# A change to a kernel

A Trainium2 kernel in raw Bass. Each change is traced through the code before it is run; then its result is given, and at the end why.

## The inputs

From the reference program:

~~~python
D_MODEL = 1024
BATCH = 1
SEQ = 128
DEPTH = 2
DEC_BATCH = 1
DEC_SEQ = 512
PAST_LEN = 128
GRID_W = 64
N_EVEN = (DEPTH + 1) // 2
N_ODD = DEPTH // 2
EPS = 1e-6
H_MLA = 8
Q_RANK = 256
KV_RANK = 128
MLA_NOPE = 64
ROPE_DIM = 32
MLA_QK = MLA_NOPE + ROPE_DIM
MLA_V = 64
ROPE_BASE = 10000.0
Q_BLOCK = 128
H_RET = 4
RET_DK = 64
RET_DV = 128
RET_CHUNK = 128
EVEN_IN = Q_RANK + KV_RANK + ROPE_DIM + 2 * H_RET * RET_DK + 2 * H_RET * RET_DV
EVEN_MIX = H_MLA * MLA_V + H_RET * RET_DV
CONV_DIM = 1024
CONV_W = 31
N_GROUPS = 4
EXP_PER_GROUP = 8
N_EXPERTS = N_GROUPS * EXP_PER_GROUP
TOP_K = 2
D_EXPERT = 256
EXPERT_BLOCK = 128
kernel_name = 'hybrid_mla_retention_conformer_hmoe_dit_step'
~~~

The reference program's inputs, by name, type and shape:

~~~text
x_prompt: float32 [1, 128, 1024]
x_sample: float32 [1, 512, 1024]
cache_mla_ckv: float32 [1, 1, 128, 128]
cache_mla_krope: float32 [1, 1, 128, 32]
state_retention: float32 [1, 1, 2, 4, 64, 128]
c: float32 [1, 1024]
c_ctx: float32 [1024]
ada_w: float32 [2, 1024, 6144]
ada_b: float32 [2, 6144]
norm_mix: float32 [2, 1024]
norm_ffn: float32 [2, 1024]
ev_w_in: float32 [1, 1024, 1952]
ev_q_a_norm: float32 [1, 256]
ev_w_q_up: float32 [1, 256, 768]
ev_kv_a_norm: float32 [1, 128]
ev_w_kv_up: float32 [1, 128, 1024]
ev_q_norm: float32 [1, 96]
ev_k_norm: float32 [1, 96]
ev_ret_decay: float32 [1, 2, 4]
ev_ret_gn: float32 [1, 512]
ev_w_out: float32 [1, 1024, 1024]
od_w_in: float32 [1, 1024, 2048]
od_dw: float32 [1, 31, 1024]
od_dw_b: float32 [1, 1024]
od_ln_g: float32 [1, 1024]
od_ln_b: float32 [1, 1024]
od_w_out: float32 [1, 1024, 1024]
moe_w_group: float32 [2, 1024, 4]
moe_b_group: float32 [2, 4]
moe_w_expert: float32 [2, 1024, 32]
moe_b_expert: float32 [2, 32]
moe_w_up: float32 [2, 32, 1024, 512]
moe_w_down: float32 [2, 32, 256, 1024]
~~~

## The kernel

This version passes the check below. Parts that the changes do not touch are left out, as marked.

~~~python
from contextlib import ExitStack
import concourse.bass as bass
from concourse import mybir
F32 = mybir.dt.float32
I32 = mybir.dt.int32
U32 = mybir.dt.uint32
ALU = mybir.AluOpType
ACT = mybir.ActivationFunctionType
AX = mybir.AxisListType
P = 128
D = 1024
KD = D // P
SAMPLE, CONTEXT = 512, 128
T = SAMPLE + CONTEXT
NT = T // P
ST = SAMPLE // P
PAST = 128
GRID_W = 64
EPS = 1e-6
HEADS, NOPE, ROPE, VD = 8, 64, 32, 64
QK = NOPE + ROPE
QRANK, KVRANK = 256, 128
RH, RK, RV = 4, 64, 128
EVEN_IN = QRANK + KVRANK + ROPE + 2 * RH * RK + 2 * RH * RV
Z_KR = QRANK + KVRANK
Z_RQ = Z_KR + ROPE
Z_RK = Z_RQ + RH * RK
Z_RV = Z_RK + RH * RK
Z_RG = Z_RV + RH * RV
CONV = 1024
TAPS = 31
HALO = TAPS // 2
PADW = HALO + SAMPLE + HALO + CONTEXT + HALO
SPAN = SAMPLE + HALO + CONTEXT
CTX0 = SAMPLE + HALO
GROUPS, PER, EXPERTS, TOPK, FF = 4, 8, 32, 2, 256
ROUTE = GROUPS + EXPERTS
ROWS = T * TOPK
RT = ROWS // P
BLK = 64
MAXBLK = (T + BLK - 1) // BLK
ALLBLK = ROWS // BLK + EXPERTS
SLOT = 2048
SLOTS = 9
PER_EXPERT = 3
MORE = 9
PLACES = ((3, 4, 5), (9, 10, 11), (12, 13, 14), (6, 7, 8), (0, 1, 2), (15, 16, 17))
NPLACE = len(PLACES)
NB = ALLBLK + 2
HALFROW = D // 2
C_ID, C_ONE, C_TRI = 0, P, 2 * P
D_A1, D_U, D_A2, D_L = 0, P, 2 * P, 3 * P
C_COS = 3 * P
C_SIN = C_COS + ST * 16
C_POS = C_SIN + ST * 16
C_PRI4 = C_POS + 4
C_PRI8 = C_PRI4 + 4
C_THR = C_PRI8 + 8
C_EPS = C_THR + MAXBLK - 1
C_IOTA = C_EPS + 1
C_VAL = C_IOTA + BLK
C_HALF = C_VAL + 2 * NT
C_W = C_HALF + 1
V_ADAB, V_COND, V_NMIX = 0, 96, 112
V_NFFN, V_DWB, V_LNG, V_LNB, V_GN, V_QA = 0, 16, 24, 32, 40, 44
V_ROWS = (128, 46, 128, TAPS * 8 - 128)
A_H = 0
A_QT = 0
A_Z = 5120
A_KT = A_Z + NT * EVEN_IN
A_V = A_KT + 6144
ARENA = A_V + 3072
A_BLK = 0
A_XROW = 1024
# ... lines 75 to 80 stand in the diff
A_U = 5120
A_CV = A_U + KD * PADW
A_DG = A_CV + KD * SPAN
PE_TAPS = 5
LAST_TAPS = 16
A_CB = A_DG + 2 * PE_TAPS * P
A_DL = A_CB + SPAN
SEG = T // 2
HALF = (SPAN + 1) // 2
LATE_TAPS = 5
assert A_LAND + LAND * HALFROW <= A_SLOT and A_HTOK + NT * D <= ARENA and A_DL + LAST_TAPS * P <= ARENA
assert 2 * NT * NB <= NT * (ROUTE + 9 * PER)
def ada(n):
    return "ada%d" % (n // 24), n % 24
Z_ORDER = (2, 3, 4, 5, 1, 6, 7, 0)
Z_TILES = 8 * NT
RET0 = 4 * NT
FRONT_SLOTS = 7
def ada_beside(i):
    g, r = 1 + i // 8, i % 8
    return [] if r == 0 else [8 * g + r - 1] if r < 7 else [8 * g + 6, 8 * g + 7]
def weight_plan():
    plan = [("ada0", j) for j in range(8)]
    for n, c in enumerate(Z_ORDER):
        plan += [("ev_in", c)] + [ada(m) for i in range(NT * n, NT * n + NT) for m in ada_beside(i)]
    plan += [("q_up", 0), ("kv_up", 0)]
    plan += [("ev_out", j) for j in range(4)]
    plan += [("expert0", i) for i in range(PER_EXPERT * EXPERTS)]
    plan += [("od_in", j) for j in range(8)]
    plan += [("od_out", j) for j in range(4)]
    plan += [("expert1", i) for i in range(PER_EXPERT * EXPERTS)]
    return plan
def slot_of(plan):
    out, n, cycle = [], 4, FRONT_SLOTS
    for kind, j in plan:
        if kind.startswith("expert"):
            out.append(PLACES[j // PER_EXPERT % NPLACE][j % PER_EXPERT])
            n, cycle = 0, SLOTS
        else:
            out.append(n % cycle)
            n += 1
    return out
def build(nc, io):
    f = io
    ctx = ExitStack()
    with ctx:
        def sb(name, shape, dt=F32):
            return ctx.enter_context(nc.sbuf_tensor(name, shape, dt))
        def sem(name):
            return ctx.enter_context(nc.semaphore(name))
        xT = sb("xT", [P, KD, T])
        arena = sb("arena", [P, ARENA])
        ring = sb("ring", [P, SLOTS, SLOT])
        cst = sb("cst", [P, C_W])
        vrow = arena[:, A_V:A_V + 4 * P].rearrange("p (g n) -> p g n", g=4)
        vecT = sb("vecT", [P, 4, P])
        scT = sb("scT", [P, KD, 32])
        modT = sb("modT", [P, 2, 48, 2])
        modA = sb("modA", [P, 4, KD, 2])
        wr = sb("wr", [P, KD, ROUTE])
        rb = sb("rb", [P, 2, ROUTE])
        kvg = sb("kvg", [P, KVRANK])
        qkg = sb("qkg", [P, 2, QK])
        gcol = sb("gcol", [P, 2])
        dec = sb("dec", [P, 2 * RH])
        decw = sb("decw", [P, 3, 2 * RH])
        edge = sb("edge", [P, 6, RH])
        cache_cT = sb("cache_cT", [P, P])
        ss = sb("ss", [P, 2, 16])
        stat = sb("stat", [P, RH, 6])
        mv = sb("mv", [P, RH, 2])
        rmv = sb("rmv", [P, RH])
        nmx = sb("nmx", [P, 2])
        cmx = sb("cmx", [P, 2, 4])
        den = sb("den", [P, 2])
        rden = sb("rden", [P, 2])
        r1 = sb("r1", [P, 12, NT])
# ... lines 158 to 164 stand in the diff
        spare = sb("spare", [1, 2], I32)
        tick = sb("tick", [P, 4])
        PS = ctx.enter_context(nc.psum_tensor("PS", [P, 8, 512], F32))
        h_rows = nc.dram_tensor("h_rows", (2 * T, HALFROW), F32).ap()
        y_rows = nc.dram_tensor("y_rows", (2 * ROWS, HALFROW), F32).ap()
        ident = cst[:, C_ID:C_ID + P]
        ones = cst[:, C_ONE:C_ONE + P]
        tri = cst[:, C_TRI:C_TRI + P]
        eps = cst[:, C_EPS:C_EPS + 1]
        hT = arena[:, A_H:A_H + KD * T].rearrange("p (k t) -> p k t", k=KD)
        z = arena[:, A_Z:A_Z + NT * EVEN_IN].rearrange("p (t n) -> p t n", t=NT)
        xtok = arena[:, A_Z:A_Z + NT * D].rearrange("p (t n) -> p t n", t=NT)
        A_K = A_KT
        states = arena[:, A_K:A_K + ST * 512].rearrange("p (t h n) -> p t h n", t=ST, h=RH)
        upd = arena[:, A_K + 2048:A_K + 2048 + NT * 512].rearrange("p (t h n) -> p t h n", t=NT, h=RH)
        def four(off):
            return arena[:, off:off + 4 * P].rearrange("p (h n) -> p h n", h=4)
        rqkT = [four(A_K + 4608), four(A_K + 5120)]
        qfbT = [four(A_K + 5632), four(A_V)]
        kfb = arena[:, A_V:A_V + 512].rearrange("p (h n) -> p h n", h=RH)
        qfb = arena[:, A_V + 512:A_V + 1024].rearrange("p (h n) -> p h n", h=RH)
        rsc = [four(A_V + 1024), four(A_V + 2048)]
        onrm = z[:, :, Z_RQ:Z_RQ + RH * RV]
        mtmp = arena[:, A_V + 1024:A_V + 2048].rearrange("p (a n) -> p a n", a=8)
        dist = arena[:, A_V + 2048:A_V + 2560]
        mask = arena[:, A_V + 2560:A_V + 3072].rearrange("p (h n) -> p h n", h=RH)
        qT = arena[0:QK, A_QT:A_QT + HEADS * T].rearrange("p (h t) -> p h t", h=HEADS)
        kT = arena[0:QK, A_KT:A_KT + HEADS * 768].rearrange("p (h t) -> p h t", h=HEADS)
        vS = arena[:, A_V:A_V + 3072].rearrange("p (j h n) -> p j h n", j=6, h=HEADS)
        front = ring[:, FRONT_SLOTS:SLOTS, :].rearrange("p s n -> p (s n)")
        cT = front[:, 0:3 * NT * P].rearrange("p (t j n) -> p t j n", t=NT, j=3)
        mrow = front[:, 1920:2432]
        rope = front[:, 2432:2944].rearrange("p (a t n) -> p a t n", a=4, t=ST)
        krr = front[:, 2944:3136].rearrange("p (t n) -> p t n", t=NT + 1)
        diag = front[:, 3136:3776].rearrange("p (t n) -> p t n", t=NT)
        rope1 = front[:, 3136:3392].rearrange("p (h n) -> p h n", h=HEADS)
        rope2 = front[:, 3392:3648].rearrange("p (h n) -> p h n", h=HEADS)
        hs = front[:, 3776:3824].rearrange("p (b a n) -> p b a n", b=3, a=2)
        krb = front[:, 3824:3840]
        krt = front[:, 3840:3936].rearrange("p (a n) -> p a n", a=3)
        prob = [z[:, :, 0:P], z[:, :, P:2 * P]]
        probT = [z[:, :, Z_RQ:Z_RQ + 512], z[:, :, Z_RQ + 512:Z_RQ + 1024]]
        oret = z[:, :, Z_RG:Z_RG + 512]
        oT = arena[:, A_QT:A_QT + KD * T].rearrange("p (k t) -> p k t", k=KD)
        htok = arena[:, A_HTOK:A_HTOK + NT * D].rearrange("p (t n) -> p t n", t=NT)
        ygat = arena[:, A_YG:A_YG + 2 * NT * D].rearrange("p (t c n) -> p t c n", t=NT, c=2)
        xrow = arena[:, A_XROW:A_XROW + HALFROW]
        xblk = arena[:, A_BLK:A_BLK + 512].rearrange("p (k n) -> p k n", k=KD)
        gsil = arena[:, A_BLK + 512:A_BLK + 640]
        gact = arena[:, A_BLK + 640:A_BLK + 768]
        hblk = arena[:, A_BLK + 768:A_BLK + 896].rearrange("p (i n) -> p i n", i=2)
        land = [arena[:, A_LAND + r * HALFROW:A_LAND + (r + 1) * HALFROW] for r in range(LAND)]
        yblk = [arena[:, A_YBLK + r * HALFROW:A_YBLK + (r + 1) * HALFROW] for r in range(LAND)]
        def slot(s):
            if s < SLOTS:
                return ring[:, s, :]
            return arena[:, A_SLOT + (s - SLOTS) * SLOT:A_SLOT + (s - SLOTS + 1) * SLOT]
        upad = arena[:, A_U:A_U + KD * PADW].rearrange("p (k t) -> p k t", k=KD)
        cv = arena[:, A_CV:A_CV + KD * SPAN].rearrange("p (k t) -> p k t", k=KD)
        cv2 = arena[:, 0:KD * SPAN].rearrange("p (k t) -> p k t", k=KD)
        tapd = arena[:, A_DG:A_DG + 2 * PE_TAPS * P].rearrange("p (b w n) -> p b w n", b=2, w=PE_TAPS)
        cache_in = sb("cache_in", [P, KVRANK + ROPE])
        cvn = arena[:, 0:KD * T].rearrange("p (k t) -> p k t", k=KD)
        cvb = arena[:, A_CB:A_CB + SPAN]
        tapl = arena[:, A_DL:A_DL + LAST_TAPS * P].rearrange("p (w n) -> p w n", w=LAST_TAPS)
        scratch = sb("scratch", [P, 3 * HEADS * QK])
        qkraw = scratch[:, :].rearrange("p (b n) -> p b n", b=3)
        qksq = z[:, 0, Z_RQ:Z_RQ + HEADS * QK]
        octx = scratch[:, 0:4 * P].rearrange("p (k t) -> p k t", k=4)
        cell = [0]
        def cells(*shape):
            n = 1
            for x in shape:
                n *= x
            cell[0] += n
            assert cell[0] <= 3 * HEADS * QK
            names = " ".join("abc"[:len(shape)])
            return scratch[:, cell[0] - n:cell[0]].rearrange(
                f"p ({names}) -> p {names}", **dict(zip("abc", shape))) if len(shape) > 1 \
                else scratch[:, cell[0] - n:cell[0]]
# ... lines 245 to 256 left out
        gather_at = cells(NB).bitcast(U32)
        scatter_at = cells(NB).bitcast(U32)
# ... lines 259 to 266 left out
        def ev(name):
            if name not in S:
                S[name] = sem(name)
            return S[name]
# ... lines 271 to 335 left out
        def _(sp):
# ... lines 337 to 353 left out
            def expert_done(e):
                blocks = sp.value_load(tab[0:1, bass.ds(e, 1)], min_val=1, max_val=MAXBLK)
                before = sp.value_load(tab[0:1, bass.ds(e + EXPERTS, 1)], min_val=0, max_val=ALLBLK)
# ... lines 357 to 381 left out
            def load_part(l, e, j, s):
                if j < 2:
                    src = f["moe_w_up"][l, bass.ds(e, 1), 512 * j:512 * j + 512, :] \
                        .rearrange("e (k p) n -> p (e k) n", p=P)
                    sp.dma_start(slot(s).rearrange("p (k n) -> p k n", k=4), src).then_inc(ring_full[s], 16)
                else:
                    src = f["moe_w_down"][l, bass.ds(e, 1), :, :].rearrange("e (k p) n -> p (e k) n", p=P)
# ... lines 389 to 436 left out
        def _(pe):
# ... lines 438 to 727 left out
            def moe(l):
# ... lines 729 to 784 left out
                def up(n, p, laps):
# ... lines 786 to 788 left out
                    for k in range(KD):
                        if k % 4 == 0:
                            pe.wait_ge(ring_full[s[k // 4]], laps(PER_EXPERT * p + k // 4))
# ... lines 792 to 802 left out
                def down(n, p, laps):
                    s = PLACES[p]
                    w = slot(s[2]).rearrange("p (k n) -> p k n", k=2)
                    pe.wait_ge(ring_full[s[2]], laps(PER_EXPERT * p + 2))
                    pe.wait_ge(ev(f"hblk_c{l}"), n + 1)
                    pe.wait_ge(ev(f"yblk_c{l}"), n + 1)
# ... lines 809 to 813 left out
                def expert(e, p, laps, next_laps):
                    blocks = pe.value_load(tab[0:1, bass.ds(e, 1)], min_val=1, max_val=MAXBLK)
                    before = pe.value_load(tab[0:1, bass.ds(e + EXPERTS, 1)], min_val=0, max_val=ALLBLK)
                    with pe.If(blocks > 1):
                        with pe.Fori(1, blocks) as b:
                            turn(before + b - 1)
                            up(before + b, p, laps)
                            down(before + b - 1, p, laps)
# ... lines 822 to 825 left out
                    down(end - 1, p, laps)
# ... lines 827 to 879 left out
            def ln_sums(src, k, b, name, count):
                pe.wait_ge(ev(name), count)
# ... lines 882 to 908 left out
        def _(act):
# ... lines 910 to 1144 left out
            def moe(l):
# ... lines 1146 to 1158 left out
                act.wait_ge(ev(f"yblk_c{l}"), 1)
                after4 = act.value_load(tab[0:1, 2 * EXPERTS + 1:2 * EXPERTS + 2], min_val=EXPERTS - LAND - 1,
# ... lines 1161 to 1166 left out
                def take_first(n):
                    act.wait_ge(ev(f"down_mm{l}"), n + 2)
                    act.activation(yblk[n], PS[:, 2, :], ACT.Copy).then_inc(ev(f"yblk_c{l}"), 1)
                def take_block(j):
                    act.wait_ge(ev(f"down_mm{l}"), j + (LAND + 2))
                    act.wait_ge(ev(f"y_free{l}"), j + 1)
                    act.activation(arena[:, bass.ds(A_YBLK + (j & (LAND - 1)) * HALFROW, HALFROW)], PS[:, 2, :],
                                   ACT.Copy).then_inc(ev(f"yblk_c{l}"), 1)
                gate_half(0)
                for n in range(LAND):
                    gate_half(n + 1)
                    take_first(n)
                with act.Fori(0, after4) as j:
                    gate_half(j + (LAND + 1))
# ... lines 1181 to 1183 left out
                act.activation(tick[:, 2:3], eps, ACT.Copy).then_inc(ev(f"yblk_c{l}"), LAND - 1)
# ... lines 1185 to 1223 left out
        def _(dve):
# ... lines 1225 to 1492 left out
            def moe(l):
# ... lines 1494 to 1582 left out
                dve.scalar_tensor_tensor(out=tab[0:1, 2 * EXPERTS + 1:2 * EXPERTS + 2], scalar=float(-LAND - 1), **total) \
                    .then_inc(ev("tab"), 1)
                link(dve.scalar_tensor_tensor(out=spare[0:1, 0:1], scalar=float(LAND - 1), **total))
# ... lines 1586 to 1595 left out
                dve.tensor_copy(scatter_at[:, :], where[:, 0:NB])
                link(dve.tensor_scalar(where[:, NB:2 * NB], where[:, 0:NB], float(ROWS), -float(ROWS),
                                       ALU.is_ge, ALU.mult))
                tt(gather_at[:, :], where[:, 0:NB], where[:, NB:2 * NB], ALU.add).then_inc(ev("gating"), 1)
                dve.wait_ge(ev("tab"), 5 * l + 5)
                for name in ("act", "up_mm", "h_t", "down_mm", "yblk_c", "xblk_c"):
# ... lines 1602 to 1604 left out
                def take_landed(n):
                    dve.wait_ge(ev(f"landed{l}"), n + 1)
                    src = land[n] if isinstance(n, int) else \
                        arena[:, bass.ds(A_LAND + (n & (LAND - 1)) * HALFROW, HALFROW)]
# ... lines 1609 to 1700 left out
        def _(pool):
# ... lines 1702 to 1737 left out
                second = bc(qkg[:, a, NOPE + 16:QK].unsqueeze(1), [P, ST, 16])
                pool.tensor_tensor(rope[:, 2 * a, :, 0:16], cos, first, ALU.mult)
                pool.tensor_tensor(rope[:, 2 * a, :, 16:32], cos, second, ALU.mult)
                link(pool.tensor_tensor(rope[:, 2 * a + 1, :, 0:16], sin, second, ALU.mult))
                pool.tensor_scalar(rope[:, 2 * a + 1, :, 0:16], rope[:, 2 * a + 1, :, 0:16], -1.0, None, ALU.mult)
                link(pool.tensor_tensor(rope[:, 2 * a + 1, :, 16:32], sin, first, ALU.mult))
            pool.tensor_scalar(krt[:, 0, 0:1], cst[:, 0:1], 1.0, None, ALU.mult).then_inc(ev("pool_set"), 1)
            pool.wait_ge(ev("upd_c"), NT)
            for d in range(2):
                pool.dma_start(f["new_state"][0, 0, d].rearrange("h k v -> k h v"),
                               upd[d * RK:(d + 1) * RK, ST, :, :]).then_inc(ev("side_out"), 16)
            def turned_key(t):
                if t < NT:
                    z_until(pool, z_index(1, t))
                if t < ST:
                    kr = z[:, t, Z_KR:Z_RQ]
                    pool.tensor_tensor(krt[:, 0, :], kr, rope[:, 2, t, :], ALU.mult)
                    pool.tensor_tensor(krt[:, 1, 0:16], kr[:, 16:32], rope[:, 3, t, 0:16], ALU.mult)
                    link(pool.tensor_tensor(krt[:, 1, 16:32], kr[:, 0:16], rope[:, 3, t, 16:32], ALU.mult))
                    link(pool.tensor_tensor(krr[:, t, :], krt[:, 0, :], krt[:, 1, :], ALU.add))
                    return
                link(pool.tensor_tensor(krr[:, t, :], z[:, t, Z_KR:Z_RQ] if t == ST else cache_in[:, KVRANK:],
                                        qkg[:, 1, NOPE:QK], ALU.mult))
            turned_key(NT)
            for t in range(NT):
                turned_key(t)
            pool.dma_start(f["new_krope"][0, 0], z[:, ST, Z_KR:Z_RQ]).then_inc(ev("side_out"), 16)
            pool.wait_ge(ev("lat_n"), NT)
            pool.dma_start(f["new_ckv"][0, 0], z[:, ST, QRANK:Z_KR]).then_inc(ev("side_out"), 16)
            for u, (kind, t) in enumerate(UNITS):
                raw = qkraw[:, u % 3, :].rearrange("p (h n) -> p h n", h=HEADS)[:, :, NOPE:QK]
                wide = [P, HEADS, ROPE]
                if kind == "k":
                    if u >= 3:
                        pool.wait_ge(ev("hd_t"), u - 2)
                    pool.tensor_copy(raw, bc(krr[:, t, :].unsqueeze(1), wide)).then_inc(ev("rope_p"), 1)
                    continue
                pool.wait_ge(ev("head_a"), 3 * u + 1)
                if t == ST:
                    pool.tensor_tensor(raw, raw, bc(qkg[:, 0, NOPE:QK].unsqueeze(1), wide), ALU.mult) \
                        .then_inc(ev("rope_p"), 1)
                    continue
                half = [P, HEADS, 16]
                pool.tensor_tensor(rope1, raw, bc(rope[:, 0, t, :].unsqueeze(1), wide), ALU.mult)
                pool.tensor_tensor(rope2[:, :, 0:16], raw[:, :, 16:32], bc(rope[:, 1, t, 0:16].unsqueeze(1), half), ALU.mult)
                link(pool.tensor_tensor(rope2[:, :, 16:32], raw[:, :, 0:16], bc(rope[:, 1, t, 16:32].unsqueeze(1), half),
                                        ALU.mult))
                pool.tensor_tensor(raw, rope1, rope2, ALU.add).then_inc(ev("rope_p"), 1)
                pool.wait_ge(ev("rope_p"), u + 1)
            for hp in range(4):
                pool.wait_ge(ev("o_c"), 3 + hp)
                pool.tensor_copy(oT[:, 2 * hp, SAMPLE:T], octx[:, hp, :]).then_inc(ev("octx_c"), 1)
            def moe(l):
                q = 2 * l + 1
                ctx_mod(q)
                if l == 0:
                    pool.wait_ge(ev("side_out"), 64)
                def settle(i):
                    pool.tensor_tensor(pool_tick[:, i:i + 1], cst[:, 0:1], cst[:, 0:1], ALU.mult)
                def tick(i, name):
                    pool.tensor_tensor(pool_tick[:, i:i + 1], cst[:, 0:1], cst[:, 0:1], ALU.mult) \
                        .then_inc(ev(f"{name}{l}"), 1)
                def gather(r, col):
                    pool.indirect_dma_start(land[r], None, h_rows[:, :], bass.IndirectOffsetOnAxis(ap=col, axis=0),
                                            bounds_check=2 * T - 1, oob_is_err=False).then_inc(ev(f"x_rows{l}_{r % 2}"), 16)
                def scatter(r, col):
                    pool.indirect_dma_start(y_rows[:, :], bass.IndirectOffsetOnAxis(ap=col, axis=0), yblk[r], None,
                                            bounds_check=2 * ROWS - 1, oob_is_err=False).then_inc(ev(f"y_sent{l}_{r % 2}"), 16)
                def landed(r, lap):
                    pool.wait_ge(ev(f"x_rows{l}_{r % 2}"), 32 * lap + 16 * (r // 2 + 1))
                    tick(4 * r, "landed")
                def freed(r, lap):
                    pool.wait_ge(ev(f"y_sent{l}_{r % 2}"), 32 * lap + 16 * (r // 2 + 1))
                    tick(4 * r + 1, "y_free")
                pool.wait_ge(ev("gating"), GATING * l + 7)
                pool.wait_ge(ev("h_sent"), 16 * NT * (l + 1))
                gather(0, gather_at[:, 0:1])
                gather(1, gather_at[:, 1:2])
                for b in range(2 * LAND):
                    landed(b % LAND, b // LAND)
# ... lines 1818 to 1836 stand in the diff
                with pool.Fori(0, laps) as g:
# ... lines 1838 to 1856 stand in the diff
            for t in range(NT):
                pool.wait_ge(ring_full[SLOTS + t], back_full[0, t])
            ctx_mod(2)
            pool.memset(upad[:, :, 0:HALO], 0.0)
            pool.memset(upad[:, :, HALO + SAMPLE:HALO + CTX0], 0.0)
            pool.memset(upad[:, :, PADW - HALO:PADW], 0.0).then_inc(ev("tap_d"), 1)
            for j in range(KD):
                if 2 <= j < KD - 1:
                    pool.wait_ge(ev("tap_mm"), j - 1)
                for w in range(pe_taps(j)):
                    r = w * KD + j
                    pool.tensor_scalar(tap_diag(j, w), ident, vecT[:, 2 + r // P, r % P:r % P + 1], None,
                                       ALU.mult).then_inc(ev("tap_d"), 1)
            moe(1)
_INS = ['x_prompt', 'x_sample', 'cache_mla_ckv', 'cache_mla_krope', 'state_retention', 'c', 'c_ctx', 'ada_w', 'ada_b',
        'norm_mix', 'norm_ffn', 'ev_w_in', 'ev_q_a_norm', 'ev_w_q_up', 'ev_kv_a_norm', 'ev_w_kv_up', 'ev_q_norm',
        'ev_k_norm', 'ev_ret_decay', 'ev_ret_gn', 'ev_w_out', 'od_w_in', 'od_dw', 'od_dw_b', 'od_ln_g', 'od_ln_b',
        'od_w_out', 'moe_w_group', 'moe_b_group', 'moe_w_expert', 'moe_b_expert', 'moe_w_up', 'moe_w_down']
_OUTS = [("y_prompt", (1, CONTEXT, D)), ("y_sample", (1, SAMPLE, D)), ("new_ckv", (1, 1, CONTEXT, KVRANK)),
         ("new_krope", (1, 1, CONTEXT, ROPE)), ("new_state", (1, 1, 2, RH, RK, RV))]
def shape_constants():
    import numpy as np
    c = np.zeros((P, C_W), np.float32)
    i = np.arange(P)
    c[:, C_ID:C_ID + P] = np.eye(P)
    c[:, C_ONE:C_ONE + P] = 1.0
    c[:, C_TRI:C_TRI + P] = i[:, None] < i[None, :]
    d = i[None, :] - i[:, None]
    dist = np.concatenate([np.maximum(d, 0), d >= 0, np.maximum(-d, 0), d <= 0], axis=1).astype(np.float32)
    freqs = np.float32(10000.0) ** (-np.arange(8, dtype=np.float32) / np.float32(8))
    tok = np.arange(SAMPLE)
    ang = np.concatenate([(tok // GRID_W)[:, None] * freqs, (tok % GRID_W)[:, None] * freqs], axis=1)
    for off, v in ((C_COS, np.cos(ang)), (C_SIN, np.sin(ang))):
        c[:, off:off + ST * 16] = v.reshape(ST, P, 16).transpose(1, 0, 2).reshape(P, ST * 16)
    c[:, C_POS:C_POS + 4] = np.stack([P - 1 - i, i + 1, i, P - i], axis=1)
    c[:, C_PRI4:C_PRI4 + 4] = np.arange(4, 0, -1)
    c[:, C_PRI8:C_PRI8 + 8] = np.arange(8, 0, -1)
    c[:, C_THR:C_THR + MAXBLK - 1] = BLK * np.arange(1, MAXBLK)
    c[:, C_EPS] = EPS
    c[:, C_IOTA:C_IOTA + BLK] = np.arange(BLK)
    c[:, C_VAL:C_VAL + 2 * NT] = 1 + i[:, None] + P * np.arange(2 * NT)[None, :]
    c[:, C_HALF] = i // BLK - 2
    return c, dist
def kernel(**inputs):
    import numpy as _np
    import concourse.bacc as _bacc
    from concourse import mybir as _mybir
    from concourse.bass_utils import run_bass_kernel_spmd as _run
    nc = _bacc.Bacc("TRN2", target_bir_lowering=False, num_devices=1)
    arrays, io = {}, {}
    named = {name: _np.ascontiguousarray(inputs[name]) for name in _INS}
    named["consts"], named["distances"] = shape_constants()
    for name, a in named.items():
        arrays[f"in_{name}"] = a
        io[name] = nc.dram_tensor(f"in_{name}", a.shape, _mybir.dt.from_np(a.dtype), kind="ExternalInput").ap()
    for name, shape in _OUTS:
        io[name] = nc.dram_tensor(f"out_{name}", shape, F32, kind="ExternalOutput").ap()
    build(nc, io)
    r = _run(nc, [arrays], core_ids=[0])
    return tuple(r.results[0][f"out_{name}"] for name, _ in _OUTS)
~~~

## The check

Each version is built for the chip and then run in the instruction-level simulator with its race detector on. The run must end, and the outputs must be finite and agree with the reference within bounds. A version can fail by a data race, a semaphore race, a deadlock, NaN or inf, wrong values, a read of memory that it has not written, or a refusal by the build. The simulator fills memory that was never written with NaN and refuses most reads of bytes that still belong to an earlier tile.

## Change 1, to the kernel above

~~~diff
--- before.py
+++ after.py
@@ -75,6 +75,7 @@
 A_YBLK = 1536
 A_LAND = 3584
 LAND = 4
+LAG = 2
 A_SLOT = ARENA - MORE * SLOT
 A_YG = A_SLOT
 A_HTOK = A_SLOT + 6 * SLOT
@@ -158,7 +159,7 @@
         cnt = sb("cnt", [P, 6, EXPERTS])
         posf = sb("posf", [P, 2, NT])
         gather_col = sb("gather_col", [P, LAND], U32)
-        pool_tick = sb("pool_tick", [P, 4 * LAND])
+        pool_tick = sb("pool_tick", [P, 5 * LAND])
         scatter_col = sb("scatter_col", [P, LAND], U32)
         wtok = sb("wtok", [P, 2, NT])
         tab = sb("tab", [1, 2 * EXPERTS + 3], I32)
@@ -1818,19 +1819,18 @@
                     if b >= 2:
                         pool.wait_ge(ev(f"x_taken{l}"), b - 1)
                     gather((b + 2) % LAND, gather_at[:, b + 2:b + 3])
+                    if b >= LAG:
+                        pool.wait_ge(ev(f"yblk_c{l}"), b - LAG + 2)
+                        scatter((b - LAG) % LAND, scatter_at[:, b - LAG:b - LAG + 1])
                     if b >= LAND:
-                        pool.wait_ge(ev(f"yblk_c{l}"), b - LAND + 2)
-                        scatter(b % LAND, scatter_at[:, b - LAND:b - LAND + 1])
-                    if b >= LAND + 1:
-                        freed((b - 1) % LAND, (b - LAND - 1) // LAND)
+                        freed(b % LAND, b // LAND - 1)
                 pool.wait_ge(ev("tab"), 5 * l + 5)
                 laps = pool.value_load(tab[0:1, 2 * EXPERTS + 2:2 * EXPERTS + 3], min_val=EXPERTS // LAND - 2,
                                        max_val=ALLBLK // LAND - 2)
-                def columns(r, g, count, ahead):
+                def columns(r, g, count):
                     settle(4 * r + 2)
-                    if ahead:
-                        pool.tensor_copy(gather_col[:, r:r + 1], gather_at[:, bass.ds(4 * g + (2 * LAND + r + 2), 1)])
-                    pool.tensor_copy(scatter_col[:, r:r + 1], scatter_at[:, bass.ds(4 * g + (LAND + r), 1)]) \
+                    pool.tensor_copy(gather_col[:, r:r + 1], gather_at[:, bass.ds(4 * g + (2 * LAND + r + 2), 1)])
+                    pool.tensor_copy(scatter_col[:, r:r + 1], scatter_at[:, bass.ds(4 * g + (2 * LAND + r - LAG), 1)]) \
                         .then_inc(ev(f"column{l}"), 1)
                     pool.wait_ge(ev(f"column{l}"), count)
                     settle(4 * r + 3)
@@ -1838,19 +1838,24 @@
                     for r in range(LAND):
                         landed(r, g + 2)
                         pool.wait_ge(ev(f"x_taken{l}"), 4 * g + (2 * LAND + r - 1))
-                        pool.wait_ge(ev(f"yblk_c{l}"), 4 * g + (LAND + r + 2))
-                        columns(r, g, 4 * g + (r + 1), True)
+                        columns(r, g, 4 * g + (r + 1))
                         gather((r + 2) % LAND, gather_col[:, r:r + 1])
-                        scatter(r, scatter_col[:, r:r + 1])
-                        freed((r - 1) % LAND, g + (0 if r == 0 else 1))
-                for r in range(LAND):
-                    if r < 2:
-                        landed(r, laps + 2)
-                    pool.wait_ge(ev(f"yblk_c{l}"), 4 * laps + (LAND + r + 2))
-                    columns(r, laps, 4 * laps + (r + 1), False)
-                    scatter(r, scatter_col[:, r:r + 1])
-                    freed((r - 1) % LAND, laps + (0 if r == 0 else 1))
-                pool.wait_ge(ev(f"y_sent{l}_1"), 32 * laps + 64)
+                        pool.wait_ge(ev(f"yblk_c{l}"), 4 * g + (2 * LAND + r - LAG + 2))
+                        settle(4 * LAND + r)
+                        scatter((r - LAG) % LAND, scatter_col[:, r:r + 1])
+                        freed(r, g + 1)
+                for r in range(LAG):
+                    landed(r, laps + 2)
+                    pool.tensor_copy(scatter_col[:, r:r + 1], scatter_at[:, bass.ds(4 * laps + (2 * LAND + r - LAG), 1)]) \
+                        .then_inc(ev(f"column{l}"), 1)
+                for r in range(LAG):
+                    pool.wait_ge(ev(f"yblk_c{l}"), 4 * laps + (2 * LAND + r - LAG + 2))
+                    pool.wait_ge(ev(f"column{l}"), 4 * laps + LAG)
+                    settle(4 * LAND + r)
+                    scatter((r - LAG) % LAND, scatter_col[:, r:r + 1])
+                for r in range(2):
+                    pool.wait_ge(ev(f"y_sent{l}_{r}"), 32 * laps + 64)
+                    settle(4 * r + 2)
                 pool.tensor_tensor(pool_tick[:, 0:1], cst[:, 0:1], cst[:, 0:1], ALU.mult).then_inc(ev("y_done"), 1)
             moe(0)
             pool.wait_ge(ev("comb"), 2 * NT)
~~~

### Trace

1. The hunks in order:
 - `LAG = 2` is added; `pool_tick` grows from 16 to 20 columns.
 - Prologue (b = 0..7): the scatter of block b-4 becomes a scatter of block b-2. `freed` for block b-5 becomes `freed` for block b-4, issued after that scatter. This touches `yblk`, `y_rows`, `yblk_c`, `y_sent{l}_0/1` and `y_free`.
 - `columns` loses `ahead`; its scatter index becomes 4g + 8 + r - 2.
 - Loop: the `yblk_c` wait moves below the gather, a `settle(16 + r)` is added, the scatter goes to slot (r - 2) % 4, and `freed` becomes `freed(r, g + 1)`.
 - Tail: two rounds replace four, with all copies first, then two scatters, then waits on both `y_sent` semaphores.

2. `pool_tick` space and indices. `settle(4 * LAND + r)` reaches columns 16..19, and the tile has 20. Older cells are 4r, 4r+1, 4r+2 and 4r+3, at most 15. Growth is 16 bytes per partition. The operands are a [P,1] SBUF output and `cst`, which are legal on this engine.

3. Does every block get scattered once? In the prologue b = 2..7 sends blocks 0..5. Loop lap g sends 4g + 6 + r: lap 0 gives 6, 7, 8, 9, and the last lap ends at 4·laps + 5. The tail sends 4·laps + 6 and 4·laps + 7. The total is 4·laps + 8, as in the old version, whose tail ended at 4·laps + 4 + 3. Slots agree: block 6 goes from (0 - 2) % 4 = 2, and 6 % 4 = 2.

4. Is `yblk` full when scattered? ACT waits for `yblk_c` >= 1 before any output, and `take_first(n)` raises it to n + 2. Block j therefore needs j + 2. The prologue waits for b - 2 + 2, the loop for 4g + 6 + r + 2, and the tail for 4·laps + 6 + r + 2; all equal j + 2. The last block asks for 4·laps + 9. With N real blocks ACT reaches N + 1, and the final tick adds 3, so N = 4·laps + 5 just reaches it. The counts close.

5. Can the shorter lag deadlock? At trip b, Pool has signalled landed(b) and issued gather(b+2) before waiting for output b-2. PE runs `up(before + b...)` and then `down(before + b - 1...)`, so output b-2 follows up(b-1). Block b-1 had landed at the trip before. The bodies of `turn` and the DVE block loop are left out; the printed order shows no need for block b+1. For `y_free`, `take_block(j)` writes block j + 4 and needs j + 1, that is, block j freed. Pool frees block b-4 at trip b, before it waits for output b-1 at trip b+1. Pool's wait for output b-2 needs only block b-6 freed, done at trip b-2. No cycle appears.

6. `y_free` total: the prologue gives 4 (b = 4..7) and the loop 4·laps, so 4·laps + 4. ACT's loop covers blocks from 4 up to at most 4·laps + 7, needing at most 4·laps + 4. The dropped tail ticks are not needed.

7. Are the column tiles reused safely? `scatter_col[:, r]` is rewritten at trip b; it last served the scatter issued at trip b-4, of block b-6. `freed` at trip b-2 waited for block b-6. `gather_col[:, r]` last served block b-2, landed at trip b-2. In the tail the `column` count is 4·laps + 2, and both copies precede the waits. These hold as far as the waits mean what they name.

8. What do the `y_sent` waits mean? The semaphore is chosen by `r % 2`, so blocks of equal parity share one. `freed(r, lap)` waits for `32 * lap + 16 * (r // 2 + 1)`. Block 0 needs `y_sent_0` >= 16, block 2 needs 32, block 4 needs 48.

 Old order by hand: b = 4 scatters block 0. b = 5 scatters block 1, then waits for block 0 (`y_sent_0` >= 16). b = 6 scatters block 2, then waits for block 1. When block 2 was issued, block 0 was already complete; each semaphore had one transfer in flight.

 New order: b = 2 scatters block 0 onto `y_sent_0`. b = 3 scatters block 1 onto `y_sent_1`. b = 4 scatters block 2 onto `y_sent_0`, and only then runs `freed(0, 0)`, waiting for `y_sent_0` >= 16.

9. Does anything complete block 0 before block 2 is issued? The Pool lines between are `landed(3)`, `landed(4 % 4)`, `x_taken`, a gather and the `yblk_c` >= 4 wait. None waits on `y_sent_0`. `landed` waits on `x_rows`, a different DMA's semaphore. `yblk_c` at 4 shows that ACT filled block 2, which needs no `y_free`. So transfers 0 and 2 can both be in flight with 32 increments heading for one semaphore, and the wait at 16 can be met by a mixture.

10. Does queue order rescue it? Both scatters are issued by Pool. The Trainium skill, on DMA, says all 16 engines post a separate +1, that engines finish independently, and that two in-flight DMAs sharing a semaphore can pass an earlier threshold with the earlier data not fully landed. It asks for one semaphore per in-flight slot. So the issue order does not help.

11. Middle trip g = 1, r = 0 (b = 12): scatter of block 10, slot 2, onto `y_sent_0`; then `freed(0, 2)` waits for 64 + 16 = 80, naming block 8, issued at b = 10. Block 8 was not awaited before block 10 went out: the same overlap. The consequence is that `y_free` may let ACT overwrite `yblk[0]` while block 8 is still being read.

12. Gathers for contrast: `landed(b)` waits on parity b before gather(b+2), same parity, is issued; one in flight each. The tail's waits for 32·laps + 64 are full totals and cannot be met early.

13. Weighing. Block counts, slots, columns, thresholds of `yblk_c` and the cells close. The fault is that scatter(b-2) precedes `freed` of b-4 on the same two-way semaphore, met first at b = 4 in moe(0) and recurring on every later trip. The overwriting of `yblk` is a later, schedule-dependent consequence. The forecast is a semaphore race.

Verdict before the run: it fails with a semaphore race (chance of passing: 9 in 100).

### Result

The version failed with a semaphore race.

~~~text
SemaphoreRace: Pool (I-9261) waits for semaphore $245 y_sent0_0 >= 16, which can be met by Pool (I-9239) (incremented it to 16) and also by Pool (I-9259) (incremented it to 32): on hardware the wait may pass after either.
~~~

## Trying a fix

Steps 8 and 9 found it: I-9239 (16) matches block 0's scatter, I-9259 (32) block 2's, issued before `freed(0, 0)` waits for `y_sent0_0` >= 16. Waiting before each same-parity scatter cures it; the tail's scatters need 32·laps + 48 too, since the loop stops freeing at block 4·laps + 3.

~~~diff
--- before.py
+++ after.py
@@ -1820,9 +1820,9 @@
                         pool.wait_ge(ev(f"x_taken{l}"), b - 1)
                     gather((b + 2) % LAND, gather_at[:, b + 2:b + 3])
+                    if b >= LAND:
+                        freed(b % LAND, b // LAND - 1)
                     if b >= LAG:
                         pool.wait_ge(ev(f"yblk_c{l}"), b - LAG + 2)
                         scatter((b - LAG) % LAND, scatter_at[:, b - LAG:b - LAG + 1])
-                    if b >= LAND:
-                        freed(b % LAND, b // LAND - 1)
                 pool.wait_ge(ev("tab"), 5 * l + 5)
                 laps = pool.value_load(tab[0:1, 2 * EXPERTS + 2:2 * EXPERTS + 3], min_val=EXPERTS // LAND - 2,
@@ -1841,8 +1841,8 @@
                         columns(r, g, 4 * g + (r + 1))
                         gather((r + 2) % LAND, gather_col[:, r:r + 1])
+                        freed(r, g + 1)
                         pool.wait_ge(ev(f"yblk_c{l}"), 4 * g + (2 * LAND + r - LAG + 2))
                         settle(4 * LAND + r)
                         scatter((r - LAG) % LAND, scatter_col[:, r:r + 1])
-                        freed(r, g + 1)
                 for r in range(LAG):
                     landed(r, laps + 2)
@@ -1852,4 +1852,5 @@
                     pool.wait_ge(ev(f"yblk_c{l}"), 4 * laps + (2 * LAND + r - LAG + 2))
                     pool.wait_ge(ev(f"column{l}"), 4 * laps + LAG)
+                    pool.wait_ge(ev(f"y_sent{l}_{r}"), 32 * laps + 48)
                     settle(4 * LAND + r)
                     scatter((r - LAG) % LAND, scatter_col[:, r:r + 1])
~~~

Every scatter now follows a wait that covers its same-parity predecessor, in prologue, loop and tail, so each `y_sent` semaphore has one transfer in flight. The moved waits name scatters issued two trips earlier, so they close no cycle. `y_free` still totals 4·laps + 4, and no semaphore or memory is added. The remaining risk is a second fault around the tail's copies or its `settle` cells that the first message hid. Chance of passing: 87 in 100.

The patched version passed the check.

The run confirms that moving `freed` closes the race; the patched version was not run on a chip. In the tail it orders more than needed: "the tail's scatters need 32·laps + 48 too" is false, because the only later `y_sent` waits ask for the full 32·laps + 64. `LAG = 2` stays, but same-parity scatters no longer overlap. One `y_sent` semaphore per slot would be another place to mend, at the price of more semaphores, if the kernel can still get them.

## Why change 1 failed

A wait for part of a shared semaphore's count names a transfer only if the next one's increments are ordered after that wait, or after the increments it counts. The race message and the Trainium skill's DMA page bear this out. Before the change, `freed` for the older block stood ahead of the next same-parity scatter.

On a chip, `y_free` could let ACT overwrite a `yblk` slot still being sent (not run).

The trace in hindsight. The forecast was right: steps 8 and 9 decided it. Step 9's list of lines is not complete: trip 3 also holds a gather, the `yblk_c` >= 3 wait and block 1's scatter. None of them waits on `y_sent_0`, so its answer stands. Step 12 holds too: the tail's full totals cannot be met early, so the tail needed no added wait.

Step 11's 80 recounts: blocks 0, 2, 4, 6 and 8 make five sixteens. Step 4's "ACT reaches N + 1" rests partly on left-out lines after the ACT loop, and step 5 on left-out bodies. The patched version keeps those counts and ran to the end, which settles both doubts for its own simulated run; it raises `y_free` before the `yblk_c` wait, where the failed version raised it after. The `yblk` overwrite in step 11 was not run; the patched version removes it by waiting first.

To carry over. When a change moves a DMA issue earlier, or a wait on its semaphore later, check that the previous transfer on the same semaphore is awaited before the new one is issued, wherever a later wait asks for less than the full total of both.
